# A change to a kernel

A Trainium2 kernel in Tile. Each change is traced through the code before it is run; then its result is given, and at the end why.

## The inputs

From the reference program:

~~~python
D_MODEL = 1024
BATCH = 1
SEQ = 256
DEPTH = 2
N_MIXERS = 2
N_GLA_LAYERS = (DEPTH + 1) // 2
N_ATTN_LAYERS = DEPTH // 2
GRID_W = 64
GLA_HEADS = 4
GLA_KEY_DIM = D_MODEL // 2
GLA_VAL_DIM = D_MODEL
GLA_DK = GLA_KEY_DIM // GLA_HEADS
GLA_DV = GLA_VAL_DIM // GLA_HEADS
GLA_GATE_RANK = 16
GLA_GATE_NORMALIZER = 16.0
GLA_CHUNK = 64
GLA_IN_DIM = 2 * GLA_KEY_DIM + 2 * GLA_VAL_DIM + 2 * GLA_GATE_RANK
ATTN_HEAD_DIM = 128
ATTN_Q_HEADS = D_MODEL // ATTN_HEAD_DIM
ATTN_KV_HEADS = 2
ATTN_GROUP = ATTN_Q_HEADS // ATTN_KV_HEADS
ATTN_QKV_DIM = (ATTN_Q_HEADS + 2 * ATTN_KV_HEADS) * ATTN_HEAD_DIM
QUERY_BLOCK = 128
ROPE_THETA = 10000.0
ROPE_PAIRS_PER_AXIS = ATTN_HEAD_DIM // 4
D_FF = 2816
CONV_WIDTH = 3
NORM_EPS = 1e-6
N_A = (DEPTH + 1) // 2
N_B = DEPTH // 2
WIDTH = 3 * D_MODEL // 2
LRU_HEADS = 12
LRU_BLOCK = WIDTH // LRU_HEADS
CONV_A = 4
CONV_B = 3
LRU_C = 8.0
_drawn_inputs = setup_inputs
def setup_inputs(seed=0):
    out = dict(first_inputs(seed))
    for name, value in second_inputs(seed + 1).items():
        if name != "x":
            out[name + "_2"] = value
    return out
def setup_inputs(seed=0):
    import zlib
    import numpy as np
    out = dict(_drawn_inputs(seed))
    spreads = {}
    factors = {'norm_mix': 3.498,
     'norm_ffn': 4.679,
     'gla_norm': 7.648,
     'attn_q_norm': 8.0,
     'attn_k_norm': 8.0,
     'ffn_b_conv': 4.774,
     'norm_g_2': 3.184,
     'a_conv_b_2': 9.587,
     'a_gate_b_2': 33.029,
     'final_g_2': 8.026}
    for name, (base, spread) in spreads.items():
        noise = np.random.default_rng([zlib.crc32(name.encode()), seed]).standard_normal(out[name].shape)
        drawn = base * np.exp(spread * noise) if base else spread * noise
        out[name] = __import__('jax').numpy.asarray(drawn.astype(out[name].dtype))
    for name, factor in factors.items():
        out[name] = (out[name] * factor).astype(out[name].dtype)
    return out
~~~

## The kernel

This version passes the check below. Parts that the changes do not touch are left out, as marked.

~~~python
import math
import concourse.bass as bass
import concourse.tile as tile
from concourse import mybir
from concourse._compat import with_exitstack
F32 = mybir.dt.float32
F32R = mybir.dt.float32r
I32 = mybir.dt.int32
AF = mybir.ActivationFunctionType
ALU = mybir.AluOpType
AX = mybir.AxisListType
P = 128
T = 256
DM = 1024
KD = DM // P
DFF = 2816
KF = DFF // P
WID = 1536
KW = WID // P
EPS = 1e-6
VQ = 4
def _plan():
    chunks = []
    def pairs(units):
        for i in range(0, len(units), 2):
            chunks.append(units[i:i + 2])
    def cols(w, lay, nk, c0, n, r0=0):
        return [(w, lay, r0, nk, c0 + P * f, P) for f in range(n)]
    def down(w, lay, nk):
        if nk == KD:
            pairs(cols(w, lay, nk, 0, KD))
        elif nk == KF:
            pairs([(w, lay, r * P, n, P * f, P) for f in range(KD) for r, n in ((0, 8), (8, 7), (15, 7))])
        else:
            parts = [(f, 0) for f in range(4)] + [(f, 6) for f in range(4)]
            parts += [(f, r) for f in range(4, KD) for r in (0, 6)]
            pairs([(w, lay, r * P, 6, P * f, P) for f, r in parts])
    def ffn(lay):
        for i in range(KF):
            chunks.append([("ffn_w_up", lay, 0, KD, P * i, P), ("ffn_w_up", lay, 0, KD, DFF + P * i, P)])
        down("ffn_w_down", lay, KF)
    g = "gla_w_in"
    chunks.append([(g, 0, 0, KD, 3072, 32)])
    qk = [cols(g, 0, KD, 512 * i + P * h, 1) for h in range(4) for i in range(2)]
    chunks.extend(qk[:2])
    for i in range(2, 8, 2):
        chunks.append(qk[i] + qk[i + 1])
    pairs(cols(g, 0, KD, 2048, 4))
    for h in range(4):
        chunks.append([(g, 0, 0, 4, 1024 + 256 * h, 256), (g, 0, 512, 4, 1024 + 256 * h, 256)])
    pairs(cols(g, 0, KD, 2560, 4))
    down("gla_w_out", 0, KD)
    ffn(0)
    a = "attn_w_qkv"
    pairs(cols(a, 0, KD, 1024, 2))
    pairs(cols(a, 0, KD, 0, VQ))
    chunks.append([(a, 0, 0, 4, 1280, 256), (a, 0, 512, 4, 1280, 256)])
    pairs(cols(a, 0, KD, P * VQ, 8 - VQ))
    down("attn_w_out", 0, KD)
    ffn(1)
    r = "a_w_in_2"
    gates = [[("a_gate_w_2", 0, 512 * i, 4, 0, 256)] for i in range(3)]
    gate = lambda j, n=1: cols(r, 0, KD, P * j, n)
    conv = lambda j: cols(r, 0, KD, WID + P * j, 2)
    pairs(conv(0) + conv(2) + conv(4))
    chunks.append(gates[0])
    pairs(conv(6) + conv(8))
    chunks.append(gates[1])
    pairs(conv(10) + gate(0))
    chunks.append(gates[2])
    pairs(gate(1, 11))
    down("a_w_out_2", 0, KW)
    s = "b_w_in_2"
    for j in range(KW):
        chunks.append([(s, 0, 0, KD, WID + P * j, P), (s, 0, 0, KD, 2 * WID + P * j, P)])
        chunks.append([(s, 0, 0, KD, P * j, P), (s, 0, 0, KD, 3 * WID + P * j, P)])
    down("b_w_out_2", 0, KW)
    return chunks
def _ncols(u):
    return u[3] * u[5]
_VEC = [
    ("norm_mix", 16), ("norm_ffn", 16), ("norm_g_2", 16), ("final_g_2", 8),
    ("gla_b_gate_f", 4), ("gla_b_gate_b", 4), ("gla_norm", 2),
    ("ffn_w_conv", 6 * 2 * KF), ("ffn_b_conv", 2 * 2 * KF),
    ("attn_q_norm", 1), ("attn_k_norm", 1),
    ("a_conv_w_2", 4 * KW), ("a_conv_b_2", KW), ("a_gate_b_2", 2 * KW), ("a_lambda_2", KW),
    ("b_conv_w_2", 3 * KW),
]
_VOFF = {}
# ... lines 90 to 93 left out
NV = _nv
@with_exitstack
def kernel_body(ctx, tc, xT, wall, vecs_d, trig_d, mask_d, gatew_d, out):
    nc = tc.nc
    V, A, PE = nc.vector, nc.scalar, nc.tensor
    NRAW, NS, LA = 5, 6, 5
    cpool = ctx.enter_context(tc.tile_pool(name="cpool", bufs=1))
    rawp = ctx.enter_context(tc.tile_pool(name="rawp", bufs=NRAW))
    splp = ctx.enter_context(tc.tile_pool(name="splp", bufs=NS))
    widep = ctx.enter_context(tc.tile_pool(name="widep", bufs=44))
    slab = ctx.enter_context(tc.tile_pool(name="slab", bufs=14))
    smallp = ctx.enter_context(tc.tile_pool(name="smallp", bufs=24))
    psp = ctx.enter_context(tc.tile_pool(name="psp", bufs=8, space=bass.MemoryType.PSUM))
    ctx.enter_context(tc.manual_schedule())
    cnt = [0]
    def nm(s):
        cnt[0] += 1
        return f"{s}_{cnt[0]}"
    def S(s, dt=F32):
        return slab.tile([P, T], dt, tag="s", name=nm(s))
    def W(s, dt=F32):
        return widep.tile([P, 2 * T], dt, tag="w", name=nm(s))
    def small(s):
        return smallp.tile([P, 16], F32, tag="sm", name=nm(s))
    def bank(s):
        return psp.tile([P, 512], F32, tag="b", name=nm(s))
    def ubank(s):
        return psp.tile([P, 512], F32, tag="b", name=nm(s))[:, 0:T]
    def f32(t):
        return t.bitcast(F32)
    def tt(o, a, b, op):
        V.tensor_tensor(o, a, b, op=op)
    def ts(o, i, s, op=ALU.mult):
        V.tensor_scalar(out=o, in0=i, scalar1=s, scalar2=None, op0=op)
    def stt(o, a, s, b, op0=ALU.mult, op1=ALU.mult):
        V.scalar_tensor_tensor(o, a, s, b, op0=op0, op1=op1)
    sets = [None]
    def act(o, i, f, **kw):
        A.activation(o, i, f, **kw)
        if f not in (AF.Copy, AF.Identity, AF.Square, AF.Abs, AF.Relu, AF.Exp, AF.Ln):
            sets[0] = f
    L, R = slice(0, T), slice(T, 2 * T)
    B0, B1 = slice(0, P), slice(P, T)
    def halves(t):
        return t if isinstance(t, tuple) else (t[:, L], t[:, R])
    def by2(t):
        return t.rearrange("p (b t) -> p b t", b=2)
    xin = cpool.tile([P, 8 + KD * T], F32, name="xin")
    xall = xin[:, 8:]
    x = [xall[:, k * T:(k + 1) * T] for k in range(KD)]
    vecs = cpool.tile([P, NV], F32, name="vecs")
    trig = cpool.tile([P, 512], F32, name="trig")
    mask = cpool.tile([P, P], I32, name="mask")
    ident = cpool.tile([P, P], F32, name="ident")
    ones = cpool.tile([P, P], F32, name="ones")
    cst = cpool.tile([P, 2], F32, name="cst")
    L8 = cpool.tile([P, 2 * KW], F32, name="L8")
    c_eps, c_one = (cst[:, i:i + 1] for i in range(2))
    def vec(name, i=0, n=1):
        o = _VOFF[name] + i
        return vecs[:, o:o + n]
# ... lines 155 to 158 left out
    for c, us in enumerate(chunks):
        o = 0
        offs.append(off)
        for u in us:
            units.append((c, o, _ncols(u), u))
            o += _ncols(u)
        off += P * o
    NU = len(units)
    raws = {}
    hl = {}
    st = dict(dma=0, hi=0, lo=0, cur=0)
    def emit_dma():
        c = st["dma"]
        if c >= len(chunks):
            return
        st["dma"] += 1
        n = sum(_ncols(u) for u in chunks[c])
        t = rawp.tile([P, 2048], F32, tag="raw", name=nm("raw"))
        nc.sync.dma_start(out=t[:, :n], in_=wall[offs[c]:offs[c] + P * n].rearrange("(p c) -> p c", p=P))
        raws[c] = t
    def emit_hi(on_dve=False):
        u = st["hi"]
        st["hi"] += 1
        c, o, n, w = units[u]
        if w[0] == "a_gate_w_2":
            hl[u] = [raws[c]]
            return
        hi = splp.tile([P, 1024], F32R, tag="hi", name=nm("hi"))
        if on_dve:
            V.tensor_copy(hi[:, :n], raws[c][:, o:o + n])
        else:
            act(hi[:, :n], raws[c][:, o:o + n], AF.Copy)
        hl[u] = [hi]
    def emit_lo():
        u = st["lo"]
        st["lo"] += 1
        c, o, n, w = units[u]
        if w[0] == "a_gate_w_2":
            return
        hi = hl[u][0]
        lo = splp.tile([P, 1024], F32R, tag="lo", name=nm("lo"))
        tt(lo[:, :n], raws[c][:, o:o + n], f32(hi)[:, :n], ALU.subtract)
        hl[u].append(lo)
        if u + 1 >= NU or units[u + 1][0] != c:
            raws.pop(c)
            emit_dma()
    tasks = []
    def at(step, fn, post=0):
        cnt[0] += 1
        tasks.append((step, post, cnt[0], fn))
    def run_tasks(step, post):
        while True:
            due = sorted(t for t in tasks if (t[0], t[1]) <= (step, post))
            if not due:
                return
            tasks.remove(due[0])
            due[0][3]()
    def split_to(uh, ul):
        while st["hi"] <= min(uh, NU - 1):
            emit_hi()
        while st["lo"] <= min(ul, NU - 1):
            emit_lo()
    def step(mms, n=1):
        u = st["cur"]
        split_to(u + n - 1, u + n - 1)
        mms([hl.pop(u + i) for i in range(n)])
        last = u + n - 1
        st["cur"] = last
        run_tasks(last, 0)
        la = min(LA, 2 + last)
        split_to(last + la, last + la - 1)
        run_tasks(last, 1)
        st["cur"] = last + 1
    def mm3(ps, wh, wl, xh, xl, first, last):
        PE.matmul(ps, lhsT=wh, rhs=xh, start=first, stop=False)
        PE.matmul(ps, lhsT=wh, rhs=xl, start=False, stop=False)
        PE.matmul(ps, lhsT=wl, rhs=xh, start=False, stop=last)
    def fmaj(a, k0=0, nk=KD, ps=None):
        n, _, m = units[st["cur"]][3][3:6]
        p = ubank("pu") if ps is None else ps
        here = st["cur"]
        def mm(w):
            h, l = w[0]
            for k in range(n):
                s = slice(k * m, (k + 1) * m)
                mm3(p[:m], h[:, s], l[:, s], *halves(a[k0 + k]), k0 + k == 0, k0 + k == nk - 1)
        step(mm)
        return p, here
    def fgroup(a, n, plan):
        ps = [ubank("pu") for _ in range(n)]
        def mm(w):
            for e in plan:
                if callable(e):
                    e()
                    continue
                i, k0, k1 = e
                h, l = w[i]
                for k in range(k0, k1):
                    s = slice(k * P, (k + 1) * P)
                    mm3(ps[i], h[:, s], l[:, s], *halves(a[k]), k == 0, k == KD - 1)
        step(mm, n)
        return ps, st["cur"] - 1
    def fpair(a):
        ps, s = fgroup(a, 2, [(0, 0, KD - 1), (1, 0, KD - 1), (0, KD - 1, KD), (1, KD - 1, KD)])
        return ps[0], ps[1], s
    def tmaj(a, half, ps):
        here = st["cur"]
        def mm(w):
            h, l = w[0]
            for k in range(4):
                kk = half * 4 + k
                xh, xl = halves(a[kk])
                for b in range(2):
                    s = slice(b * P, (b + 1) * P)
                    w = slice(k * T, (k + 1) * T)
                    PE.matmul(ps[b], lhsT=xh[:, s], rhs=h[:, w], start=(kk == 0), stop=False)
                    PE.matmul(ps[b], lhsT=xh[:, s], rhs=l[:, w], start=False, stop=False)
                    PE.matmul(ps[b], lhsT=xl[:, s], rhs=h[:, w], start=False, stop=(kk == KD - 1))
        step(mm)
        return here
    def lnexp():
        if sets[0] != "lnexp":
            A.preload_act_table_set("natural_log_exp_and_others")
            sets[0] = "lnexp"
    def split_hi(src, s):
        t = W(s, F32R)
        act(t[:, L], src, AF.Copy)
        return t
    def split_lo(t, src):
        tt(t[:, R], src, f32(t)[:, L], ALU.subtract)
    def token_sums(acc, ps, c0):
        for b in range(2):
            PE.matmul(ps[:, c0 + 2 * b:c0 + 2 * b + 2], lhsT=acc[:, b * P:(b + 1) * P], rhs=ones[:, 0:2],
                      start=True, stop=True)
    def diag(cols, on_act=True):
        dg = S("dg")
        for b in range(2):
            o = dg[:, b * P:(b + 1) * P]
            if on_act:
                act(o, ident, AF.Copy, scale=cols[b])
            else:
                ts(o, ident, cols[b])
        return dg
    def spread(dg, p):
        for b in range(2):
            s = slice(b * P, (b + 1) * P)
            PE.matmul(p[:, s], lhsT=ones, rhs=dg[:, s], start=True, stop=True)
    def inv_rms(sq, n):
        p = bank("pn")[:, L]
        PE.matmul(p, lhsT=ones, rhs=sq, start=True, stop=True)
        y, t = S("rb"), S("nt")
        act(y, p, AF.Ln, scale=1.0 / n)
        act(y, y, AF.Exp, scale=-0.5)
        act(t, y, AF.Square)
        return y, t, p, -0.5 / n
    def inv_rms_end(st3):
        y, t, p, m = st3
        stt(t, p, m, t)
        stt(y, t, 1.5, y, ALU.add, ALU.mult)
        return y
    class Norm:
        def __init__(self, wname, w0):
            self.w = lambda k: vec(wname, w0 + k)
            self.act = [None] * KD
            self.sq = {}
            self.acc = None
            self.rb = None
        def hi(self, k):
            t = W("xw", F32R)
            act(t[:, L], x[k], AF.Copy, scale=self.w(k))
            self.act[k] = t
        def lo(self, k):
            t = self.act[k]
            stt(t[:, R], x[k], self.w(k), f32(t)[:, L], ALU.mult, ALU.subtract)
        def square(self, k):
            self.sq[k] = S("sq")
            act(self.sq[k], x[k], AF.Square)
        def add(self, k):
            sq = self.sq.pop(k)
            if self.acc is None:
                self.acc = sq
            elif k == 1:
                stt(self.acc, self.acc, DM * EPS / P, sq, ALU.add, ALU.add)
            else:
                tt(self.acc, self.acc, sq, ALU.add)
        def stage1(self):
            self.st = inv_rms(self.acc, DM)
        def stage2(self):
            self.rb = inv_rms_end(self.st)
        def cols(self):
            p = bank("pc")
            for b in range(2):
                PE.matmul(p[:, 2 * b:2 * b + 2], lhsT=self.rb[:, b * P:(b + 1) * P], rhs=ident[:, 0:2],
                          start=True, stop=True)
            self.col = small("col")
            act(self.col[:, 0:2], p[:, 0:4:2], AF.Copy)
        def begin(self, s):
            at(s, self.stage1)
            at(s, self.stage2, 1)
    def residual(f, p, nxt, s):
        def now():
            tt(x[f], p[:, L], x[f], ALU.add)
            nxt.hi(f)
            nxt.square(f)
        def later():
            nxt.lo(f)
            nxt.add(f)
        if f == KD - 4:
            at(s, lnexp, 1)
        if f < KD - 1:
            at(s, now, 1)
            at(s + 1, later)
        else:
            now()
            later()
            nxt.begin(s + 1)
    def out_proj(a, nxt, plan=None):
        nk = len(a)
        if nk == KW:
            ps = []
            for f in range(4):
                ps.append(fmaj(a, 0, nk)[0])
            for f in range(4):
                _, s = fmaj(a, 6, nk, ps[f])
                residual(f, ps[f], nxt, s + 1)
            for f in range(4, KD):
                p, _ = fmaj(a, 0, nk)
                _, s = fmaj(a, 6, nk, p)
                residual(f, p, nxt, s if f == KD - 1 else s + 1)
        else:
            ps, s = fgroup(a, 3, plan)
            for f in range(3):
                residual(f, ps[f], nxt, s)
            for f in range(3, KD):
                p, s = fmaj(a)
                residual(f, p, nxt, s)
    def newton(y, m, n):
        t = small("t")
        tt(t[:, :n], y[:, :n], y[:, :n], ALU.mult)
        tt(t[:, :n], t[:, :n], m[:, :n], ALU.mult)
        stt(y[:, :n], t[:, :n], 1.5, y[:, :n], ALU.add, ALU.mult)
    V.memset(ones, 1.0)
    lnexp()
    nc.sync.dma_start(out=xin[:, :8 + 2 * T], in_=xT[:, :8 + 2 * T])
    emit_dma()
    nc.sync.dma_start(out=xin[:, 8 + 2 * T:8 + 5 * T], in_=xT[:, 8 + 2 * T:8 + 5 * T])
    nc.sync.dma_start(out=xin[:, 8 + 5 * T:], in_=xT[:, 8 + 5 * T:])
    emit_dma()
    emit_dma()
    emit_dma()
    nc.sync.dma_start(out=ident, in_=trig_d[:, 512:640])
    nc.sync.dma_start(out=vecs, in_=vecs_d)
    gw_raw = [W("gwraw") for _ in range(2)]
    for i in range(2):
        nc.sync.dma_start(out=gw_raw[i][:96], in_=gatew_d[:, i * 512:(i + 1) * 512])
    emit_dma()
    nc.sync.dma_start(out=mask, in_=mask_d)
# ... lines 416 to 436 left out
    sq = [W("sq2") for _ in range(4)]
# ... lines 438 to 442 left out
    n0.acc = S("acc")
# ... lines 444 to 446 left out
    SC = 1.0 / 16.0
    gw = [W("gw", F32R) for _ in range(2)]
    qn, kn, gv, az_, la_, ek_, AA, og, sil = {}, {}, {}, {}, {}, {}, {}, {}, {}
# ... lines 450 to 452 left out
    def gw_split():
        ts(nbias[:, 0:8], vec("gla_b_gate_f", 0, 8), -1.0)
        for i in range(2):
            act(gw[i][:96], gw_raw[i][:96], AF.Copy)
            tt(gw[i][64:96], gw_raw[i][64:96], f32(gw[i])[64:96], ALU.subtract)
# ... lines 458 to 464 left out
    def evac_q(h, p):
        t = S("qn")
        stt(t, p, 1.0 / math.sqrt(P), n0.rb)
        qn[h] = t
    def evac_k(h, p):
        t = S("kn")
        tt(t, p, n0.rb, ALU.mult)
        kn[h] = t
# ... lines 473 to 485 left out
    def logsig(h):
        az, la = az_[h], la_[h]
        act(az, az, AF.Exp, scale=-1.0)
        act(az, az, AF.Ln, bias=c_one)
# ... lines 490 to 503 left out
    def exps(h):
        D, F = la_.pop(h)
        eq, ek, E = W("eq"), W("ek"), small("E")
        act(eq, D, AF.Exp, scale=-SC)
        act(ek, D, AF.Exp, scale=SC)
        act(E[:, 0:4], F[:, 0:4], AF.Exp, scale=-SC)
        ek_[h] = (eq, ek, E)
    def decayed(h):
        eq, ek, E = ek_[h]
        for t, src in ((eq, qn.pop(h)), (ek, kn.pop(h))):
            t3 = by2(t)
            tt(t3, t3, src.rearrange("p (o t) -> p o t", o=1).to_broadcast([P, 2, T]), ALU.mult)
    def crossed_q(h):
        eq, ek, E = ek_[h]
        c = W("cr")
        ts(c[:, 128:256], eq[:, 128:256], E[:, 2:3])
        ts(c[:, 0:128], eq[:, 256:384], E[:, 1:2])
        ek_[h] = (eq, ek, E, c)
    def crossed_k(h):
        eq, ek, E, c = ek_[h]
        act(c[:, 256:384], ek[:, 0:128], AF.Copy, scale=E[:, 0:1])
        act(c[:, 384:512], ek[:, 384:512], AF.Copy, scale=E[:, 3:4])
        ek_[h] = (eq, ek, c)
# ... lines 527 to 529 left out
        p0, p1 = bank("at"), bank("at")
# ... lines 531 to 537 left out
    def att_evac(h):
        p0, p1 = AA[h]
        a = W("A")
        act(a[:, L], p0[:, L], AF.Copy)
        act(a[:, R], p1[:, L], AF.Copy)
        AA[h] = (p0, p1, a)
    def att_mask(h):
        p0, p1, a = AA[h]
        V.copy_predicated(out=a[:, 0:128], mask=mask, data=p0[:, 256:384])
        V.copy_predicated(out=a[:, 384:512], mask=mask, data=p1[:, 256:384])
        AA[h] = a
# ... lines 549 to 555 left out
        sq = W("osq")
        act(sq, p, AF.Square)
        og[h] = (p, sq)
    def o_add(h):
        o, sq = og[h]
        stt(sq[:, L], sq[:, L], T * EPS / P, sq[:, R], ALU.add, ALU.add)
    def o_norm_a(h):
        lnexp()
        o, sq = og[h]
        og[h] = (o, inv_rms(sq[:, L], T))
    def o_norm_b(h):
        o, st3 = og[h]
        og[h] = (o, inv_rms_end(st3))
    def o_scale(h):
        o, rb = og[h]
# ... lines 571 to 574 left out
        og[h] = t
    def evac_g(i, p):
        if i % 2 == 0:
            sil[i // 2] = W("g")
        tt(halves(sil[i // 2])[i % 2], p, n0.rb, ALU.mult)
    def silu_g(h):
        act(sil[h], sil[h], AF.Silu)
# ... lines 582 to 588 left out
        og[h] = (yh, yl)
    def o_lo(h):
        yh, yl = og.pop(h)
        tt(yl, sil.pop(h), f32(yh), ALU.subtract)
    def evac_v(h, ps, col, store):
        t = W("v")
        for b in range(2):
            act(t[:, b * T:(b + 1) * T], ps[b], AF.Copy, scale=col[:, b:b + 1])
        store[h] = t
    at(1, gw_split, 1)
    p, _ = fmaj(n0.act)
    t0, G1 = 4, 4
    at(t0 + 4, n0.cols)
    at(t0, lambda p=p: evac_r(p))
    for h in range(4):
        e = t0 + 1 + 2 * h
        at(e, lambda h=h: logits(h), 1)
        at(e, lambda h=h: logsig(h), 1)
# ... lines 607 to 619 left out
    def g_unit(i):
        p, s = fmaj(n0.act)
        at(s + 1, lambda: evac_g(i, p))
# ... lines 623 to 626 left out
        ps = [ubank("pv"), ubank("pv")]
# ... lines 628 to 645 left out
    def g_last():
        run_tasks(st["cur"] + 9, 1)
    out_proj(ya, nf, [(0, 0, G1), g_last, (1, 0, G1), (2, 0, G1), (0, G1, 8), (1, G1, 8), (2, G1, 8)])
    def conv_ffn(lay, nrm, nxt):
        NP = 16
        hn = [None] * KD
        aa = [None] * KF
        cs = {}
        tmp = {}
        def tap(j, i):
            return vec("ffn_w_conv", lay * 6 * KF + j * 2 * KF + i)
        def norm_a(k):
            t = S("hn")
            stt(t, x[k], nrm.w(k), nrm.rb)
            tmp[k] = t
        def norm_b(k):
            hn[k] = split_hi(tmp[k], "hn")
        def norm_c(k):
            split_lo(hn[k], tmp.pop(k))
        def center(i, ps, scaled):
            us = []
            for p in ps:
                if scaled:
                    us.append(p)
                else:
                    u = S("u")
                    tt(u, p, nrm.rb, ALU.mult)
                    us.append(u)
            c = W("c")
            for g in range(2):
                act(halves(c)[g], us[g], AF.Identity, scale=tap(1, i + g * KF),
                    bias=vec("ffn_b_conv", lay * 2 * KF + i + g * KF))
            cs[i] = (c, us)
        def taps(i):
            c, us = cs[i]
            cc = halves(c)
            for g in range(2):
                stt(cc[g][:, 1:T], us[g][:, 0:T - 1], tap(0, i + g * KF), cc[g][:, 1:T], ALU.mult, ALU.add)
            for g in range(2):
                stt(cc[g][:, 0:T - 1], us[g][:, 1:T], tap(2, i + g * KF), cc[g][:, 0:T - 1], ALU.mult, ALU.add)
            cs[i] = c
        def gate(i):
            c = cs[i]
            act(c[:, R], c[:, R], AF.Silu)
            tt(c[:, L], c[:, L], c[:, R], ALU.mult)
        def hi(i):
            aa[i] = split_hi(cs[i][:, L], "a")
        def lo(i):
            split_lo(aa[i], cs.pop(i)[:, L])
        s0 = st["cur"]
        for k in range(KD):
            at(s0 + 4 + k, lambda k=k: norm_a(k), 1)
            at(s0 + 5 + k, lambda k=k: norm_b(k))
            at(s0 + 5 + k, lambda k=k: norm_c(k), 1)
        for i in range(KF):
            scaled = 2 * i >= NP
            src = hn if scaled else nrm.act
            if i == 0:
                pv, pg, s = fpair(src)
            else:
                pv, _ = fmaj(src)
                pg, s = fmaj(src)
            d = max(s + 1, s0 + 4)
            at(d, lambda i=i, pv=pv, pg=pg, sc=scaled: center(i, (pv, pg), sc))
            at(d, lambda i=i: taps(i), 1)
            at(d + 1, lambda i=i: gate(i), 1)
            e = d + 2 if i < KF - 1 else d + 1
            at(e, lambda i=i: hi(i), 0 if i < KF - 1 else 1)
            at(e, lambda i=i: lo(i), 1)
        for f in range(KD):
            p, _ = fmaj(aa, 0, KF)
            fmaj(aa, 8, KF, p)
            _, s = fmaj(aa, 15, KF, p)
            residual(f, p, nxt, s if f == KD - 1 else s + 1)
    spt = {}
    def softplus(i):
        lam = vec("a_lambda_2", 0, KW)
        n = slice(0, KW)
        if i == 0:
            for k in "edszq":
                spt[k] = small("sp")[:, n]
            act(spt["e"], lam, AF.Abs)
            act(spt["e"], spt["e"], AF.Exp, scale=-1.0)
        e, d, s, z, q = (spt[k] for k in "edszq")
        if i == 1:
            ts(d, e, 2.0, ALU.add)
            V.memset(q, 1.0 / 17.0)
            V.reciprocal(d, d)
        elif i == 2:
            tt(s, e, d, ALU.mult)
            V.tensor_scalar(out=d, in0=lam, scalar1=-1.0, scalar2=0.0, op0=ALU.mult, op1=ALU.max)
            tt(z, s, s, ALU.mult)
        elif 3 <= i < 11:
            tt(q, q, z, ALU.mult)
            ts(q, q, 1.0 / (2 * (10 - i) + 1), ALU.add)
        elif i == 11:
            stt(q, q, 2.0, s)
            tt(q, q, d, ALU.add)
        elif i == 12:
            ts(L8[:, 0:KW], q, -8.0)
            ts(L8[:, KW:2 * KW], q, 8.0)
    na = Norm("norm_mix", 8)
# ... lines 748 to 756 left out
    ka, qa, va, fq, sc = {}, {}, {}, {}, {}
    ao = [None] * KD
    def rope(store, h, p, nme):
        c, s = halves(tabs[nme])
        sq, o, t = S("rsq"), S("ro"), S("rt")
        act(sq, p, AF.Square)
        tt(o, p, c, ALU.mult)
        tt(t[0:64], p[64:128], s[64:128], ALU.mult)
        tt(t[64:128], p[0:64], s[0:64], ALU.mult)
        tt(o, o, t, ALU.add)
        store[h] = (o, sq)
    def rinv_cols():
        t, rc = small("rc"), na.col[:, 0:2]
        stt(t[:, 0:2], rc, 1.0 / P, rc)
        ts(t[:, 4:6], rc, 1.0 / math.sqrt(P))
        stt(t[:, 2:4], rc, -0.5 / P, rc)
        qa["r"] = t
    def head_sums(sqs):
        p = bank("hs")
        for i, sq in enumerate(sqs):
            token_sums(sq, p, 4 * i)
        return p
    def cols_a(p, n):
# ... lines 780 to 784 left out
        return m, y
    def cols_b(my, n, scale):
        n2 = 2 * n
        m, y = my
# ... lines 789 to 794 left out
    def over(t, n):
        return t.rearrange("p (o b) -> p o b", o=1).to_broadcast([P, n, 2])
    def heads(t, n):
        return t.rearrange("p (h b) -> p h b", h=n)
    def k_cols_a():
        ka["c"] = cols_a(head_sums([ka[0][1], ka[1][1]]), 2)
    def k_cols_b():
        y = cols_b(ka.pop("c"), 2, na.col[:, 0:2])
        for h in range(2):
            ka[h] = [ka[h][0], diag([y[:, 2 * h:2 * h + 1], y[:, 2 * h + 1:2 * h + 2]], False)]
# ... lines 805 to 811 left out
    def q_sums(h):
        qa[h], sq = qa[h]
        fq[h] = head_sums([sq])
    def q_cols_a(h):
        fq[h] = cols_a(fq[h], 1)
    def q_cols_b(h):
        fq[h] = cols_b(fq[h], 1, qa["r"][:, 4:6])[:, 0:2]
    def scores(h):
        p = bank("sc")
        q = qa.pop(h)
        for b in range(2):
            PE.matmul(p[:, b * T:(b + 1) * T], lhsT=q[:, b * P:(b + 1) * P], rhs=ka[h // 4], start=True, stop=True)
        sc[h] = p
# ... lines 825 to 834 left out
        sc[h] = (e, sm, rs)
# ... lines 836 to 840 left out
        sc[h] = e
    def transp(h):
        e = sc[h]
        p = bank("tr")
        for kb in range(2):
            for qb in range(2):
                o = kb * T + qb * P
                PE.transpose(p[:, o:o + P], e[:, qb * T + kb * P:qb * T + (kb + 1) * P], ident)
        sc[h] = p
    def transp_evac(h):
        t = W("pt")
        act(t, sc[h], AF.Copy)
        sc[h] = t
    def pv(h):
        t = sc[h]
        g = h // 4
        p = bank("pv")
        for kb in range(2):
            PE.matmul(p[:, :T], lhsT=va[0][:, kb * T + g * P:kb * T + (g + 1) * P], rhs=t[:, kb * T:(kb + 1) * T],
                      start=(kb == 0), stop=(kb == 1))
        sc[h] = p
    def pv_evac(h):
        p = sc.pop(h)
        ao[h] = split_hi(p[:, L], "ao")
        split_lo(ao[h], p[:, L])
    s0 = st["cur"]
    p0, p1, s = fpair(na.act)
    for h, p in enumerate((p0, p1)):
        at(s, lambda h=h, p=p: rope(ka, h, p, "attn_k_norm"))
    at(s0 + 1, na.cols, 1)
    at(s0 + 2, rinv_cols)
    at(s0 + 3, k_cols_a)
    at(s0 + 3, k_cols_b, 1)
    at(s0 + 4, k_scale, 1)
    for h in range(8):
        if h == VQ:
            ps = [ubank("pv"), ubank("pv")]
            tmaj(na.act, 0, ps)
            s = tmaj(na.act, 1, ps)
            at(s + 1, lambda ps=ps: evac_v(0, ps, na.col, va))
        p, s = fmaj(na.act)
        b = max(s, s0 + 4 + h)
        at(s, lambda h=h, p=p: rope(qa, h, p, "attn_q_norm"), 1)
        at(b + 1, lambda h=h: q_sums(h))
# ... lines 885 to 890 left out
        at(b + 4, lambda h=h: transp_evac(h), 1)
        at(b + 5, lambda h=h: pv(h))
        at(b + 6, lambda h=h: pv_evac(h))
    slot = [s]
    def need(k):
        def run():
            while ao[k] is None:
                slot[0] += 1
                run_tasks(slot[0], 1)
        return run
    nf = Norm("norm_ffn", 8)
    plan3 = []
    for k in range(KD):
        plan3 += [need(k)] + [(i, k, k + 1) for i in range(3)]
    out_proj(ao, nf, plan3)
    nr = Norm("norm_g_2", 0)
    conv_ffn(1, nf, nr)
    xb, rx, ag, aq = {}, {}, {}, {}
    yr = [None] * KW
    def conv_center(j, ps):
        us = [S("xu") for _ in ps]
        for u, p in zip(us, ps):
            tt(u, p, nr.rb, ALU.mult)
        c = W("xb")
        for g in range(2):
            act(halves(c)[g], us[g], AF.Identity, scale=vec("a_conv_w_2", 3 * KW + j + g), bias=vec("a_conv_b_2", j + g))
        xb[j] = (c, us)
    def conv_taps(j):
        c, us = xb.pop(j)
        for i in range(3):
            s = 3 - i
            for g in range(2):
                o = halves(c)[g][:, s:T]
                stt(o, us[g][:, 0:T - s], vec("a_conv_w_2", i * KW + j + g), o, ALU.mult, ALU.add)
        for g in range(2):
            xb[j + g] = halves(c)[g]
        xb["w", j] = c
    def gates_unit(i):
        def mm(w):
            for jj in range(4):
                j = 4 * i + jj
                p = bank("gt")
                for d in range(2):
                    s = slice(jj * T + d * P, jj * T + (d + 1) * P)
                    PE.matmul(p[:, d * T:(d + 1) * T], lhsT=w[0][0][:, s], rhs=xb[j], start=True, stop=True)
                rx[j] = p
            raws.pop(units[here][0])
            emit_dma()
        here = st["cur"]
        step(mm)
        for q in range(2):
            at(here + 1 + q, lambda j=4 * i + 2 * q: gate_sig(j))
            at(here + 1 + q, lambda j=4 * i + 2 * q: gate_xi(j), 1)
# ... lines 944 to 950 left out
    def gate_xi(j):
        xi = rx[j][1]
        tt(xi, xi, xb.pop(("w", j)), ALU.mult)
        xb.pop(j), xb.pop(j + 1)
    def decay_a(j):
        r = rx[j][0]
        a, q = W("a"), W("a2")
# ... lines 958 to 962 left out
        aq[j] = (a, q)
    def decay_b(j):
        r = rx[j][0]
        a, q = aq[j]
        stt(r, q, 1.0, r, ALU.add, ALU.mult)
        aq[j] = a
    def mult_a(j):
        r = rx[j][0]
        act(r, r, AF.Sqrt)
    def mult_b(j):
        r, xi = rx[j]
        tt(xi, xi, r, ALU.mult)
    def scan_a(j):
        a, xi = aq.pop(j), rx[j][1]
        for g in range(2):
            V.tensor_tensor_scan(out=halves(xi)[g], data0=halves(a)[g], data1=halves(xi)[g], initial=0.0,
                                 op0=ALU.mult, op1=ALU.add)
    def evac_gate(j, p):
        if j % 2 == 0:
            ag[j] = W("gg")
        tt(halves(ag[j - j % 2])[j % 2], p, nr.rb, ALU.mult)
    def fin_a(j):
        act(ag[j], ag[j], AF.Silu)
    def fin_b(j):
        g = ag[j]
        tt(g, g, rx.pop(j)[1], ALU.mult)
        h, l = W("yh", F32R), W("yl", F32R)
        act(h, g, AF.Copy)
        for i in range(2):
            yr[j + i] = (halves(h)[i], halves(l)[i])
        aq[j] = (h, l)
    def fin_c(j):
        h, l = aq.pop(j)
        tt(l, ag.pop(j), f32(h), ALU.subtract)
    s0 = st["cur"]
    def xb_units(j):
        if j == 0:
            p0, p1, s = fpair(nr.act)
        else:
            p0, _ = fmaj(nr.act)
            p1, s = fmaj(nr.act)
        d = max(s + 1, s0 + 4)
        at(d, lambda: conv_center(j, (p0, p1)))
        at(d, lambda: conv_taps(j), 1)
    def gate_unit(j):
        p, s = fmaj(nr.act)
        at(max(s + 1, s0 + 4), lambda: evac_gate(j, p))
    def plan(first, fns, js, per, post=0):
        for i, j in enumerate(js):
            for fn in fns:
                at(s0 + first + i // per, lambda j=j, fn=fn: fn(j), post)
    for i, n in enumerate((8, 9, 13, 14, 17, 18)):
        plan(n, [decay_a], [2 * i], 1, 1)
        plan(n + 1, [decay_b], [2 * i], 1, 1)
    even = range(0, KW, 2)
    plan(19, [mult_a], even, 6, 1)
    plan(20, [mult_b, scan_a], even, 2)
    for i in range(6):
        n = min(21 + i, 27) if i < 5 else 27
        plan(n, [fin_a], [2 * i], 1, 0 if i < 4 else 1)
        plan(n, [fin_b], [2 * i], 1, 1)
        plan(n + 1, [fin_c], [2 * i], 1)
    for j in (0, 2, 4):
        xb_units(j)
    gates_unit(0)
    for j in (6, 8):
        xb_units(j)
    gates_unit(1)
    xb_units(10)
    gate_unit(0)
    gates_unit(2)
    for j in range(1, KW):
        gate_unit(j)
    ns = Norm("norm_g_2", 8)
    out_proj(yr, ns)
    ys = [None] * KW
    rb2 = {}
    sv = {}
    def square_rb():
        t = S("rb2")
        tt(t, ns.rb, ns.rb, ALU.mult)
        rb2[0] = t
    def s_cx(j, pc, px):
        t, c = S("cg"), S("cv")
        tt(t, pc, rb2[0], ALU.mult)
        tt(t, px, t, ALU.mult)
        w = lambda i: vec("b_conv_w_2", i * KW + j)
        act(c, t, AF.Copy, scale=w(2))
        for i in range(2):
            s = 2 - i
            stt(c[:, s:T], t[:, 0:T - s], w(i), c[:, s:T], ALU.mult, ALU.add)
        sv[j] = c
    def s_bg(j, pb, pg):
        g = S("sg")
        tt(g, pg, ns.rb, ALU.mult)
        act(g, g, AF.Silu)
        c = sv[j]
        tt(c, pb, c, ALU.mult)
        tt(c, c, ns.rb, ALU.mult)
        sv[j] = (c, g)
    def s_mul(j):
        c, g = sv[j]
        tt(c, c, g, ALU.mult)
        ys[j] = split_hi(c, "ys")
    def s_lo(j):
        c, g = sv.pop(j)
        split_lo(ys[j], c)
    s0 = st["cur"]
    at(s0 + 4, square_rb)
    for j in range(KW):
        if j == 0:
            pc, px, s = fpair(ns.act)
        else:
            pc, _ = fmaj(ns.act)
            px, s = fmaj(ns.act)
        at(max(s + 1, s0 + 4), lambda j=j, pc=pc, px=px: s_cx(j, pc, px))
        pb, _ = fmaj(ns.act)
        pg, s = fmaj(ns.act)
        at(s + 1, lambda j=j, pb=pb, pg=pg: s_bg(j, pb, pg))
        at(s + 1, lambda j=j: s_mul(j), 1)
        at(s + 2, lambda j=j: s_lo(j))
    og = [W("xg") for _ in range(KD // 2)]
    class Last(Norm):
        def hi(self, k):
            act(halves(og[k // 2])[k % 2], x[k], AF.Copy, scale=self.w(k))
        def lo(self, k):
            pass
        def begin(self, s):
            pass
    nl = Last("final_g_2", 0)
    out_proj(ys, nl)
    nl.stage1()
    nl.stage2()
    for f in range(KD // 2):
        o3 = by2(og[f])
        tt(o3, o3, nl.rb.rearrange("p (o t) -> p o t", o=1).to_broadcast([P, 2, T]), ALU.mult)
        (nc.sync if f % 2 else nc.scalar).dma_start(
            out=out[2 * f * P:(2 * f + 2) * P, :].rearrange("(b p) t -> p b t", p=P), in_=o3)
def kernel(**inputs):
    import numpy as np
    import concourse.bacc as bacc
    from concourse.bass_utils import run_bass_kernel_spmd
    a = {k: np.asarray(v) for k, v in inputs.items()}
    f32 = np.float32
    def block(u):
        w, lay, r0, nk, c0, wd = u
        m = a[w][lay]
        m = m.reshape(-1, m.shape[-1])[r0:r0 + nk * P, c0:c0 + wd]
        return m.reshape(nk, P, wd).transpose(1, 0, 2).reshape(P, nk * wd)
    wall = np.concatenate([np.concatenate([block(u) for u in us], axis=1).ravel() for us in _plan()])
    vecs = np.empty((P, NV), f32)
    for name, n in _VEC:
        vecs[:, _VOFF[name]:_VOFF[name] + n] = a[name].reshape(n, P).T
    xT = a["x"][0].T.reshape(KD, P, T).transpose(1, 0, 2).reshape(P, KD * T)
    xT = np.concatenate([vecs[:, :8], xT], axis=1)
    gf, gb = a["gla_w_gate_up_f"][0], a["gla_w_gate_up_b"][0]
    blk = np.zeros((32, 1024), f32)
    blk[0:16, 0:512] = gf
    blk[16:32, 512:1024] = gb
    gatew = np.tile(blk, (3, 1))
    tok = np.arange(T)
    inv = (f32(10000.0) ** (-np.arange(32, dtype=f32) / f32(32))).astype(f32)
    ang = np.concatenate([(tok // 64).astype(f32)[:, None] * inv, (tok % 64).astype(f32)[:, None] * inv], axis=1).T
    trig = np.empty((P, 640), f32)
    trig[0:64, 0:T] = np.cos(ang)
    trig[64:128, 0:T] = np.cos(ang)
    trig[0:64, T:2 * T] = np.sin(ang)
    trig[64:128, T:2 * T] = -np.sin(ang)
    trig[:, 512:640] = np.eye(P, dtype=f32)
    mask = np.triu(np.ones((P, P), np.int32))
    arrays = {}
    args = []
    nc = bacc.Bacc("TRN2", target_bir_lowering=False, num_devices=1)
    for name, arr in (("xT", xT), ("wall", wall), ("vecs", vecs), ("trig", trig), ("mask", mask), ("gatew", gatew)):
        arr = np.ascontiguousarray(arr)
        arrays[f"in_{name}_dram"] = arr
        args.append(nc.dram_tensor(f"in_{name}_dram", arr.shape, mybir.dt.from_np(arr.dtype), kind="ExternalInput").ap())
    args.append(nc.dram_tensor("out_0_dram", (DM, T), F32, kind="ExternalOutput").ap())
    with tile.TileContext(nc) as tc:
        kernel_body(tc, *args)
    r = run_bass_kernel_spmd(nc, [arrays], core_ids=[0])
    got = r.results[0]["out_0_dram"]
    return np.ascontiguousarray(got.T).reshape(1, T, DM)
~~~

## The check

Each version is built for the chip and then run in the instruction-level simulator with its race detector on. The run must end, and the outputs must be finite and agree with the reference within bounds. A version can fail by a data race, a semaphore race, a deadlock, NaN or inf, wrong values, a read of memory that it has not written, or a refusal by the build. The simulator fills memory that was never written with NaN and refuses most reads of bytes that still belong to an earlier tile. Tile gives a tile its slot at its first write; tiles of one tag take their slots in the order in which the code first writes them, while other ready work may be reordered; a deadlock over slots is found when the kernel is built. The race detector takes semaphore waits and drains, with what follows from them, as order. Queue order serves between TensorE's matmuls and transposes, except in the row-tile case below; on another engine it does not order a compute instruction's write after an earlier compute instruction's read, whatever the distance. It also counts as data races, when nothing orders them, two engines on one PSUM bank and 32-partition quadrant, reads included; two matmuls from different row tiles of one tiling mode into one bank and quadrant; and two Pool instructions in which different Q7 cores both read or both write the same 16 partitions, the cores being counted from each operand's start partition. A wait on an engine's compute instruction covers its earlier compute instructions. Most reads of SBUF or PSUM bytes last written under another tensor's name are refused, padding included.

## Change 1, to the kernel above

~~~diff
--- before.py
+++ after.py
@@ -19,6 +19,8 @@
 KW = WID // P
 EPS = 1e-6
 VQ = 4
+NG = 2
+HF = [6, 0]
 def _plan():
     chunks = []
     def pairs(units):
@@ -26,14 +28,14 @@
             chunks.append(units[i:i + 2])
     def cols(w, lay, nk, c0, n, r0=0):
         return [(w, lay, r0, nk, c0 + P * f, P) for f in range(n)]
-    def down(w, lay, nk):
+    def down(w, lay, nk, first=0):
         if nk == KD:
             pairs(cols(w, lay, nk, 0, KD))
         elif nk == KF:
             pairs([(w, lay, r * P, n, P * f, P) for f in range(KD) for r, n in ((0, 8), (8, 7), (15, 7))])
         else:
-            parts = [(f, 0) for f in range(4)] + [(f, 6) for f in range(4)]
-            parts += [(f, r) for f in range(4, KD) for r in (0, 6)]
+            parts = [(f, 0) for f in range(first)] + [(f, 6) for f in range(first)]
+            parts += [(f, r) for f in range(first, KD) for r in (0, 6)]
             pairs([(w, lay, r * P, 6, P * f, P) for f, r in parts])
     def ffn(lay):
         for i in range(KF):
@@ -66,15 +68,15 @@
     chunks.append(gates[0])
     pairs(conv(6) + conv(8))
     chunks.append(gates[1])
-    pairs(conv(10) + gate(0))
+    pairs(conv(10) + gate(0, NG))
     chunks.append(gates[2])
-    pairs(gate(1, 11))
-    down("a_w_out_2", 0, KW)
+    pairs(gate(NG, KW - NG))
+    down("a_w_out_2", 0, KW, HF[0])
     s = "b_w_in_2"
     for j in range(KW):
         chunks.append([(s, 0, 0, KD, WID + P * j, P), (s, 0, 0, KD, 2 * WID + P * j, P)])
         chunks.append([(s, 0, 0, KD, P * j, P), (s, 0, 0, KD, 3 * WID + P * j, P)])
-    down("b_w_out_2", 0, KW)
+    down("b_w_out_2", 0, KW, HF[1])
     return chunks
 def _ncols(u):
     return u[3] * u[5]
@@ -176,6 +178,8 @@
         t = rawp.tile([P, 2048], F32, tag="raw", name=nm("raw"))
         nc.sync.dma_start(out=t[:, :n], in_=wall[offs[c]:offs[c] + P * n].rearrange("(p c) -> p c", p=P))
         raws[c] = t
+    def parts(u, n):
+        return [slice(0, n // 2), slice(n // 2, n)] if u == 1 else [slice(0, n)]
     def emit_hi(on_dve=False):
         u = st["hi"]
         st["hi"] += 1
@@ -187,7 +191,8 @@
         if on_dve:
             V.tensor_copy(hi[:, :n], raws[c][:, o:o + n])
         else:
-            act(hi[:, :n], raws[c][:, o:o + n], AF.Copy)
+            for s in parts(u, n):
+                act(hi[:, s], raws[c][:, o + s.start:o + s.stop], AF.Copy)
         hl[u] = [hi]
     def emit_lo():
         u = st["lo"]
@@ -197,7 +202,8 @@
             return
         hi = hl[u][0]
         lo = splp.tile([P, 1024], F32R, tag="lo", name=nm("lo"))
-        tt(lo[:, :n], raws[c][:, o:o + n], f32(hi)[:, :n], ALU.subtract)
+        for s in parts(u, n):
+            tt(lo[:, s], raws[c][:, o + s.start:o + s.stop], f32(hi)[:, s], ALU.subtract)
         hl[u].append(lo)
         if u + 1 >= NU or units[u + 1][0] != c:
             raws.pop(c)
@@ -258,9 +264,15 @@
                     mm3(ps[i], h[:, s], l[:, s], *halves(a[k]), k == 0, k == KD - 1)
         step(mm, n)
         return ps, st["cur"] - 1
-    def fpair(a):
-        ps, s = fgroup(a, 2, [(0, 0, KD - 1), (1, 0, KD - 1), (0, KD - 1, KD), (1, KD - 1, KD)])
-        return ps[0], ps[1], s
+    def fpair(a, first=False):
+        if first:
+            p, _ = fgroup(a, 2, [(0, 0, KD - 1), (1, 0, KD - 1), (0, KD - 1, KD), (1, KD - 1, KD)])
+            p = tuple(p)
+        else:
+            p = bank("pu")
+            fmaj(a, ps=p[:, L])
+            fmaj(a, ps=p[:, R])
+        return p, st["cur"] - 1
     def tmaj(a, half, ps):
         here = st["cur"]
         def mm(w):
@@ -299,13 +311,23 @@
             else:
                 ts(o, ident, cols[b])
         return dg
+    def scaled_by(p, rb):
+        u = W("u")
+        if isinstance(p, tuple):
+            for o, i in zip(halves(u), p):
+                tt(o, i, rb, ALU.mult)
+            return u
+        tt(by2(u), by2(p), rb.rearrange("p (o t) -> p o t", o=1).to_broadcast([P, 2, T]), ALU.mult)
+        return u
     def spread(dg, p):
         for b in range(2):
             s = slice(b * P, (b + 1) * P)
             PE.matmul(p[:, s], lhsT=ones, rhs=dg[:, s], start=True, stop=True)
     def inv_rms(sq, n):
         p = bank("pn")[:, L]
-        PE.matmul(p, lhsT=ones, rhs=sq, start=True, stop=True)
+        sq = sq if isinstance(sq, list) else [sq]
+        for i, t in enumerate(sq):
+            PE.matmul(p, lhsT=ones, rhs=t, start=(i == 0), stop=(i == len(sq) - 1))
         y, t = S("rb"), S("nt")
         act(y, p, AF.Ln, scale=1.0 / n)
         act(y, y, AF.Exp, scale=-0.5)
@@ -323,6 +345,7 @@
             self.sq = {}
             self.acc = None
             self.rb = None
+            self.final = False
         def hi(self, k):
             t = W("xw", F32R)
             act(t[:, L], x[k], AF.Copy, scale=self.w(k))
@@ -357,41 +380,47 @@
             at(s, self.stage2, 1)
     def residual(f, p, nxt, s):
         def now():
-            tt(x[f], p[:, L], x[f], ALU.add)
+            tt(x[f], p, x[f], ALU.add)
             nxt.hi(f)
             nxt.square(f)
         def later():
             nxt.lo(f)
             nxt.add(f)
+        def last():
+            tt(x[f], p, x[f], ALU.add)
+            nxt.square(f)
+            nxt.stage1()
+            nxt.hi(f)
+            nxt.stage2()
         if f == KD - 4:
             at(s, lnexp, 1)
         if f < KD - 1:
-            at(s, now, 1)
+            at(s, now)
             at(s + 1, later)
+        elif nxt.final:
+            at(s, last)
         else:
-            now()
-            later()
+            at(s, now)
+            at(s, later)
             nxt.begin(s + 1)
     def out_proj(a, nxt, plan=None):
         nk = len(a)
         if nk == KW:
-            ps = []
-            for f in range(4):
-                ps.append(fmaj(a, 0, nk)[0])
-            for f in range(4):
-                _, s = fmaj(a, 6, nk, ps[f])
-                residual(f, ps[f], nxt, s + 1)
-            for f in range(4, KD):
-                p, _ = fmaj(a, 0, nk)
-                _, s = fmaj(a, 6, nk, p)
-                residual(f, p, nxt, s if f == KD - 1 else s + 1)
+            ps = [fmaj(a, 0, nk)[0] for f in range(plan)]
+            for f in range(KD):
+                p = ps[f] if f < plan else ubank("pu")
+                if f >= plan:
+                    fmaj(a, 0, nk, p)
+                residual(f, p, nxt, st["cur"])
+                fmaj(a, 6, nk, p)
         else:
             ps, s = fgroup(a, 3, plan)
             for f in range(3):
                 residual(f, ps[f], nxt, s)
             for f in range(3, KD):
-                p, s = fmaj(a)
-                residual(f, p, nxt, s)
+                p = ubank("pu")
+                residual(f, p, nxt, st["cur"])
+                fmaj(a, ps=p)
     def newton(y, m, n):
         t = small("t")
         tt(t[:, :n], y[:, :n], y[:, :n], ALU.mult)
@@ -662,27 +691,31 @@
             hn[k] = split_hi(tmp[k], "hn")
         def norm_c(k):
             split_lo(hn[k], tmp.pop(k))
-        def center(i, ps, scaled):
-            us = []
-            for p in ps:
-                if scaled:
-                    us.append(p)
-                else:
-                    u = S("u")
-                    tt(u, p, nrm.rb, ALU.mult)
-                    us.append(u)
+        def center(i, p, scaled):
+            us = p
+            if not scaled:
+                us = scaled_by(p, nrm.rb)
             c = W("c")
             for g in range(2):
-                act(halves(c)[g], us[g], AF.Identity, scale=tap(1, i + g * KF),
+                act(halves(c)[g], halves(us)[g], AF.Identity, scale=tap(1, i + g * KF),
                     bias=vec("ffn_b_conv", lay * 2 * KF + i + g * KF))
-            cs[i] = (c, us)
+            d = None
+            if i < 0:
+                d = W("d")
+                for g in range(2):
+                    act(halves(d)[g][:, 0:T - 1], halves(us)[g][:, 1:T], AF.Copy, scale=tap(2, i + g * KF))
+            cs[i] = (c, us, d)
         def taps(i):
-            c, us = cs[i]
-            cc = halves(c)
+            c, us, d = cs[i]
+            cc, us = halves(c), halves(us)
             for g in range(2):
                 stt(cc[g][:, 1:T], us[g][:, 0:T - 1], tap(0, i + g * KF), cc[g][:, 1:T], ALU.mult, ALU.add)
-            for g in range(2):
-                stt(cc[g][:, 0:T - 1], us[g][:, 1:T], tap(2, i + g * KF), cc[g][:, 0:T - 1], ALU.mult, ALU.add)
+            if d is None:
+                for g in range(2):
+                    stt(cc[g][:, 0:T - 1], us[g][:, 1:T], tap(2, i + g * KF), cc[g][:, 0:T - 1], ALU.mult, ALU.add)
+            else:
+                o = by2(c)[:, :, 0:T - 1]
+                tt(o, o, by2(d)[:, :, 0:T - 1], ALU.add)
             cs[i] = c
         def gate(i):
             c = cs[i]
@@ -694,19 +727,16 @@
             split_lo(aa[i], cs.pop(i)[:, L])
         s0 = st["cur"]
         for k in range(KD):
-            at(s0 + 4 + k, lambda k=k: norm_a(k), 1)
-            at(s0 + 5 + k, lambda k=k: norm_b(k))
-            at(s0 + 5 + k, lambda k=k: norm_c(k), 1)
+            e = s0 + 4 + 4 * k // 4
+            at(e, lambda k=k: norm_a(k), 1)
+            at(e + 1, lambda k=k: norm_b(k))
+            at(e + 1, lambda k=k: norm_c(k), 1)
         for i in range(KF):
             scaled = 2 * i >= NP
             src = hn if scaled else nrm.act
-            if i == 0:
-                pv, pg, s = fpair(src)
-            else:
-                pv, _ = fmaj(src)
-                pg, s = fmaj(src)
+            p, s = fpair(src, i == 0)
             d = max(s + 1, s0 + 4)
-            at(d, lambda i=i, pv=pv, pg=pg, sc=scaled: center(i, (pv, pg), sc))
+            at(d, lambda i=i, p=p, sc=scaled: center(i, p, sc))
             at(d, lambda i=i: taps(i), 1)
             at(d + 1, lambda i=i: gate(i), 1)
             e = d + 2 if i < KF - 1 else d + 1
@@ -715,8 +745,8 @@
         for f in range(KD):
             p, _ = fmaj(aa, 0, KF)
             fmaj(aa, 8, KF, p)
-            _, s = fmaj(aa, 15, KF, p)
-            residual(f, p, nxt, s if f == KD - 1 else s + 1)
+            residual(f, p, nxt, st["cur"])
+            fmaj(aa, 15, KF, p)
     spt = {}
     def softplus(i):
         lam = vec("a_lambda_2", 0, KW)
@@ -864,8 +894,8 @@
         ao[h] = split_hi(p[:, L], "ao")
         split_lo(ao[h], p[:, L])
     s0 = st["cur"]
-    p0, p1, s = fpair(na.act)
-    for h, p in enumerate((p0, p1)):
+    p, s = fpair(na.act, True)
+    for h, p in enumerate(halves(p)):
         at(s, lambda h=h, p=p: rope(ka, h, p, "attn_k_norm"))
     at(s0 + 1, na.cols, 1)
     at(s0 + 2, rinv_cols)
@@ -907,10 +937,8 @@
     conv_ffn(1, nf, nr)
     xb, rx, ag, aq = {}, {}, {}, {}
     yr = [None] * KW
-    def conv_center(j, ps):
-        us = [S("xu") for _ in ps]
-        for u, p in zip(us, ps):
-            tt(u, p, nr.rb, ALU.mult)
+    def conv_center(j, p):
+        us = halves(scaled_by(p, nr.rb))
         c = W("xb")
         for g in range(2):
             act(halves(c)[g], us[g], AF.Identity, scale=vec("a_conv_w_2", 3 * KW + j + g), bias=vec("a_conv_b_2", j + g))
@@ -996,32 +1024,27 @@
         tt(l, ag.pop(j), f32(h), ALU.subtract)
     s0 = st["cur"]
     def xb_units(j):
-        if j == 0:
-            p0, p1, s = fpair(nr.act)
-        else:
-            p0, _ = fmaj(nr.act)
-            p1, s = fmaj(nr.act)
+        p, s = fpair(nr.act, j == 0)
         d = max(s + 1, s0 + 4)
-        at(d, lambda: conv_center(j, (p0, p1)))
+        at(d, lambda: conv_center(j, p))
         at(d, lambda: conv_taps(j), 1)
     def gate_unit(j):
         p, s = fmaj(nr.act)
         at(max(s + 1, s0 + 4), lambda: evac_gate(j, p))
-    def plan(first, fns, js, per, post=0):
-        for i, j in enumerate(js):
-            for fn in fns:
-                at(s0 + first + i // per, lambda j=j, fn=fn: fn(j), post)
-    for i, n in enumerate((8, 9, 13, 14, 17, 18)):
-        plan(n, [decay_a], [2 * i], 1, 1)
-        plan(n + 1, [decay_b], [2 * i], 1, 1)
-    even = range(0, KW, 2)
-    plan(19, [mult_a], even, 6, 1)
-    plan(20, [mult_b, scan_a], even, 2)
+    def plan(half, fn, j):
+        at(s0 + half // 2, lambda: fn(j), half % 2)
     for i in range(6):
-        n = min(21 + i, 27) if i < 5 else 27
-        plan(n, [fin_a], [2 * i], 1, 0 if i < 4 else 1)
-        plan(n, [fin_b], [2 * i], 1, 1)
-        plan(n + 1, [fin_c], [2 * i], 1)
+        plan([28, 30, 29, 29, 37, 37][i], decay_a, 2 * i)
+        plan([28, 30, 29, 29, 37, 37][i] + 1, decay_b, 2 * i)
+    for i in range(6):
+        plan([32, 31, 31, 31, 41, 41][i], mult_a, 2 * i)
+    for i in range(6):
+        plan([33, 33, 35, 35, 43, 43][i], mult_b, 2 * i)
+        plan([33, 33, 35, 35, 43, 43][i], scan_a, 2 * i)
+    for i in range(6):
+        plan([43, 43, 46, 50, 55, 55][i], fin_a, 2 * i)
+        plan([43, 43, 46, 50, 55, 55][i] + 1, fin_b, 2 * i)
+        plan([43, 43, 46, 50, 55, 55][i] + 1 + 2, fin_c, 2 * i)
     for j in (0, 2, 4):
         xb_units(j)
     gates_unit(0)
@@ -1029,12 +1052,13 @@
         xb_units(j)
     gates_unit(1)
     xb_units(10)
-    gate_unit(0)
+    for j in range(NG):
+        gate_unit(j)
     gates_unit(2)
-    for j in range(1, KW):
+    for j in range(NG, KW):
         gate_unit(j)
     ns = Norm("norm_g_2", 8)
-    out_proj(yr, ns)
+    out_proj(yr, ns, HF[0])
     ys = [None] * KW
     rb2 = {}
     sv = {}
@@ -1070,11 +1094,8 @@
     s0 = st["cur"]
     at(s0 + 4, square_rb)
     for j in range(KW):
-        if j == 0:
-            pc, px, s = fpair(ns.act)
-        else:
-            pc, _ = fmaj(ns.act)
-            px, s = fmaj(ns.act)
+        p, s = fpair(ns.act, j == 0)
+        pc, px = halves(p)
         at(max(s + 1, s0 + 4), lambda j=j, pc=pc, px=px: s_cx(j, pc, px))
         pb, _ = fmaj(ns.act)
         pg, s = fmaj(ns.act)
@@ -1087,17 +1108,16 @@
             act(halves(og[k // 2])[k % 2], x[k], AF.Copy, scale=self.w(k))
         def lo(self, k):
             pass
-        def begin(self, s):
-            pass
+        def stage1(self):
+            self.st = inv_rms([self.acc, self.sq.pop(KD - 1)], DM)
     nl = Last("final_g_2", 0)
-    out_proj(ys, nl)
-    nl.stage1()
-    nl.stage2()
-    for f in range(KD // 2):
-        o3 = by2(og[f])
-        tt(o3, o3, nl.rb.rearrange("p (o t) -> p o t", o=1).to_broadcast([P, 2, T]), ALU.mult)
-        (nc.sync if f % 2 else nc.scalar).dma_start(
-            out=out[2 * f * P:(2 * f + 2) * P, :].rearrange("(b p) t -> p b t", p=P), in_=o3)
+    nl.final = True
+    out_proj(ys, nl, HF[1])
+    for i, (f, n) in enumerate(((0, 1), (1, 1), (2, 2), (4, 2), (6, 2))):
+        o = og[f // 2][:, (f % 2) * T:(f % 2 + n) * T].rearrange("p (o t) -> p o t", o=n)
+        tt(o, o, nl.rb.rearrange("p (o t) -> p o t", o=1).to_broadcast([P, n, T]), ALU.mult)
+        (nc.sync if i % 2 else nc.scalar).dma_start(
+            out=out[f * P:(f + n) * P, :].rearrange("(b p) t -> p b t", p=P), in_=o)
 def kernel(**inputs):
     import numpy as np
     import concourse.bacc as bacc
~~~

### Trace

1. Inventory in diff order.
 - Constants and `_plan`: `NG = 2`, `HF = [6, 0]`. `down` orders the half-columns by `first`, and gate unit 1 moves ahead of `gates[2]`.
 - `emit_hi`, `emit_lo`: unit 1 is split in two column ranges (tags `hi`, `lo`).
 - `fpair`: without `first`, two feature tiles go into the L and R halves of one PSUM bank.
 - `scaled_by`: a new tag `w` tile `u` replaces two slab tiles.
 - `inv_rms`: takes a list and accumulates.
 - `residual`: `now` moves to post 0, and a `last` path is added under `final`.
 - `out_proj`: registers `residual` before the closing `fmaj`, and takes `plan` as a count when there are 12 inputs.
 - `conv_ffn`: `center`, `taps` and the norm steps are rewritten. `xb_units`, the recurrence schedule, the `b` block pairs, `Last` and the output loop also change.

2. Weight order. Does the consumption still match `_plan`? For `a_w_out_2`, `first=6` gives (0..5,0), (0..5,6), then (6,0), (6,6), (7,0), (7,6). `out_proj(yr, ns, HF[0])` runs six `fmaj(a, 0, nk)`, then `fmaj(a, 6, nk, p)` for f=0..5, then alternates for 6 and 7. For `b_w_out_2`, `first=0` gives (0,0), (0,6), (1,0) and so on, and the loop with `plan=0` does the same. Gate units 0 and 1 precede `gates_unit(2)` in both places. The orders agree.

3. Split of unit 1. n=1024 gives 0:512 and 512:1024 on both source and destination, so every column is written before the matmuls use it.

4. Shared bank. Does the R group's `start=True` spoil L? It clears the bits of the whole bank, but L's last matmul has already been issued and matmuls complete in program order. Per the Trainium skill's PSUM page only bits are cleared, not data, and nothing accumulates onto L afterwards. Readers start at `d = max(s + 1, s0 + 4)`, after both halves. `scaled_by` has one PSUM input and one SBUF input, a legal VectorE operand pair. ACT and DVE reads of one bank in the scaled case go through Tile's bank ordering.

5. Residual timing. `residual(..., st["cur"])` names the unit that the next `fmaj` consumes. `step` runs `mms(...)`, then `run_tasks(last, 0)`, so `now` follows the closing matmul. For f=7, `now` and `later` both fall at (s,0), after `later(6)` by the counter or by step. The next block's first unit therefore finds `act[7]` whole. `begin(s + 1)` gives `rb` before s0+4.

6. Recurrence schedule, relative to s0. The units are xb0 0-1, xb2 2-3, xb4 4-5, gates0 6, xb6 7-8, xb8 9-10, gates1 11, xb10 12-13, gate0 and gate1 14-15, gates2 16, gates 2..11 at 17-26, output from 27.
 - j=0: `gate_sig` 7, `decay_a` (14,0), `decay_b` (14,1), `mult_a` (16,0), `scan_a` (16,1).
 - j=2: `decay_b` and `mult_a` share (15,1). `decay_b` was registered first and has the lower counter.
 - j=10: `gate_sig` (18,0) precedes `decay_a` (18,1). `fin_a` is at (27,1) after `evac_gate(11)` at (27,0), `fin_b` at (28,0), `fin_c` at (29,0).
 - Output units 27..32 read `yr[0..5]`, of which `fin_c(4)` is at (24,1). Units 33 onward read `yr[6..11]`, ready at 29.
 Every producer precedes its consumer, and the six deferred groups are what make j=8 and j=10 safe. `decay_a` and `gate_sig` are partly unseen and are not guessed at.

7. Slots. Six partial banks plus the bank of gate 11 make seven of eight at most, and gate 11 is evacuated during unit 27. Bank f=0 is freed by `now(0)` at 33, before f=6 asks at 39. In tag `w`, around step 15 there are 8 norm tiles, 8 for r and xi, up to 8 decay tiles, and a few for xb, u and gg, about 29 of 44. `conv_ffn` near its end holds 8 + 22 plus a few. No slot cycle appears.

8. The `b` block into its projection. Step 6 relied on six leading units; this projection has `plan=0`. Is `ys[6..11]` complete when the first second-half unit runs? Let s be the unit of `pg` for j=11. The unchanged lines register:
 - `at(s + 1, lambda j=j, pb=pb, pg=pg: s_bg(j, pb, pg))`, post 0
 - `at(s + 1, lambda j=j: s_mul(j), 1)`
 - `at(s + 2, lambda j=j: s_lo(j))`, post 0
 Before the change, units s+1..s+4 were (0,0), (1,0), (2,0), (3,0) and read only `ys[0..5]`. The first read of `ys[11]` was at s+5.
 After it, unit s+1 is f=0, k0=0, reading `ys[0..5]`. Its tasks run `s_bg(11)` and `s_mul(11)`; the latter does `ys[j] = split_hi(c, "ys")`, which allocates the tile and writes only `t[:, L]`.
 Unit s+2 is `fmaj(a, 6, nk, p)` for f=0, with k=0..5, so at k=5 it reads `*halves(a[11])`, the L and R halves.

9. Could `s_lo(11)` still run earlier? In the step of s+1 the last call is `run_tasks(last, 1)`, which takes tasks up to (s+1,1); (s+2,0) is larger. In the step of s+2, `mms([...])` comes before `run_tasks(last, 0)`. `out_proj` with 12 inputs contains no early `run_tasks` like `g_last` or `need`, and `residual` only registers. So `PE.matmul(ps, lhsT=wh, rhs=xl, ...)` with `xl = ys[11][:, R]` is emitted before `split_lo` writes those bytes. As the read comes first in program order, dependency tracking can only make the write wait for it. The R half then holds bytes of an earlier wide tile in that slot, or memory never written.

10. Same question for j=10: its pg unit is s-4, so `s_lo(10)` is due at s-2 and is complete. Only j=11 is affected.

11. Final norm. `later(6)` runs at (7,0)'s unit, before `last`. `last` squares x[7], and `inv_rms` sums `acc` (0..6, with the epsilon) and `sq[7]` with start and stop on the first and second matmul. `hi(7)` fills `og[3]` R before the output loop. The output slices of 1, 1, 2, 2, 2 blocks cover 8. No fault here.

12. Weighing. Pools, banks, the recurrence and the last norm hold. One fault is certain on every schedule: with `HF[1] = 0`, the second output unit of the last block reads the low half of `ys[11]` before its only writer. The forecast is a refused read of bytes that this tile has not written, ahead of any comparison of values.

Verdict before the run: it reads memory that it has not written, or goes out of bounds (chance of passing: 4 in 100).

### Result

The version read memory that it had not written, or went out of bounds.

~~~text
RuntimeError: Attempt to read data for sbuf tensor ys_2234_10518 (id: 1290) accessed memory that's potentially conflicting with
  - xw_1594_7060 (line 117, id: 896)
~~~

## Trying a fix

Steps 8 and 9 found this fault: `ys_2234_10518` is a `ys` tile, by that trace `ys[11]`, and the bytes read still belong to `xw_1594_7060`, an earlier tag `w` tile. The repair must emit `s_lo(11)` before unit s+2's matmuls; `HF[1] = 0` stays.

~~~diff
--- before.py
+++ after.py
@@ -1102,5 +1102,5 @@
         at(s + 1, lambda j=j, pb=pb, pg=pg: s_bg(j, pb, pg))
         at(s + 1, lambda j=j: s_mul(j), 1)
-        at(s + 2, lambda j=j: s_lo(j))
+        at(s + 1 if j == KW - 1 else s + 2, lambda j=j: s_lo(j), 1 if j == KW - 1 else 0)
     og = [W("xg") for _ in range(KD // 2)]
     class Last(Norm):
~~~

For j=11 `s_lo` now falls at (s+1,1), registered after `s_mul(11)`, so it follows the write of the high half and precedes the matmuls of s+2. Both halves are then written first, and Tile makes the matmuls wait. No tile or bank is added, and other j keep their step. The remaining risk is a fault that the refused read hid in the final norm or the output loop, or wrong values; the printed lines show none. Chance of passing: 92 in 100.

The patched version passed the check.

The run confirms that with `s_lo(11)` at (s+1,1) the refused read is gone and that no fault was hidden behind it, in the final norm or the output loop; the patched version was not run on a chip. The patch cures the fault and keeps `HF = [6, 0]`. It gives up only the one-unit delay of `s_lo` for j=11.

## Why change 1 failed

The rule that decides the case is the check's: most reads of bytes that still belong to an earlier tile are refused, this matmul's read among them. The order that breaks it comes from the code, where `step` calls `mms(...)` before `run_tasks(last, 0)`. In the kernel before the change, four leading first-half units protected these lines, since none of them reads `ys[11]`.

The result on a chip would be wrong (not run): the emitted program multiplies by stale data, since the only writer of that half follows the read.

The trace in hindsight. The forecast of the failure was right. Steps 8 and 9 decided it: step 8 counts the first read of `ys[11]` at s+2 instead of s+5, and step 9 shows that `s_lo(11)` cannot be emitted before it. Step 10 recounts correctly for j=10.

Step 6 says that `decay_a` and `gate_sig` are partly unseen; step 7's estimate of about 29 wide tiles rests on them as well. The failing run settled that the build reached a program, so there was no slot deadlock. It left the final norm of step 11 open; the pass of the patched version bears that step out.

To carry over. When leading work units are removed or reordered, recount for each late producer of the preceding block at which unit each half of its tile is written, and whether the consumer's matmuls in that unit or an earlier one are emitted before the task that writes it.
